# Two-layer attention, gated recurrence and mixture-of-experts network with modulated normalisation

A Trainium2 kernel in Tile, and a series of changes to it. Each change is traced through the code, then its result is given.

The kernel runs two layers, each made of `front` (modulated normalisation, attention, a gated recurrence and the output projection) and `moe` (routing and 16 experts). Layer 0 updates two streams of 256 rows, and layer 1 updates one. In `moe` every expert draws twelve weight slots from an iterator, four each for gate, up and down, and the loads are chained on the sync queue through `loads`. `route` scores the rows and ranks the chosen ones, `onehot` builds one-hot matrices, `gather` collects 32 rows per expert and stream, and `combine` adds the weighted results back into `X`. Semaphores are generated from the access history, and tiles that share a tag take that tag's buffers in the order of their first writes.

## The inputs

The reference program's inputs, by name, type and shape:

~~~text
x: float32 [1, 256, 1024]
c: float32 [1, 1024]
ctx: float32 [1, 256, 1024]
c_ctx: float32 [1024]
w_mod: float32 [2, 1024, 6144]
b_mod: float32 [2, 6144]
w_in: float32 [2, 1024, 5376]
attn_sink: float32 [2, 8]
hgrn_lb_fw: float32 [2, 512]
hgrn_lb_bw: float32 [2, 512]
hgrn_norm_g: float32 [2, 512]
w_branch_attn: float32 [2, 512, 1024]
w_branch_hgrn: float32 [2, 512, 1024]
w_out: float32 [2, 1024, 1024]
w_router: float32 [2, 1024, 16]
w_gate: float32 [2, 16, 1024, 1024]
w_up: float32 [2, 16, 1024, 1024]
w_down: float32 [2, 16, 1024, 1024]
ln_g: float32 [2, 2, 1024]
ln_b: float32 [2, 2, 1024]
~~~

## The kernel

This version passes the check below. Parts that the changes do not touch are left out, as marked.

~~~python
import itertools
import math
from contextlib import ExitStack
import numpy as np
import concourse.bass as bass
import concourse.tile as tile
from concourse import mybir
from concourse._compat import with_exitstack
F32 = mybir.dt.float32
F32R = mybir.dt.float32r
I32 = mybir.dt.int32
AF = mybir.ActivationFunctionType
ALU = mybir.AluOpType
AX = mybir.AxisListType
PSUM = bass.MemoryType.PSUM
D = 1024
KT = D // 128
DEPTH = 2
HEADS = 8
DH = 64
NE = 16
CAP = 32
FF = 1024
HH = 4
IN_DIM = 5376
EPS = 1e-6
ALPHA = (2 * DEPTH) ** 0.25
O_QA, O_KA, O_VA, O_QH, O_ZF, O_ZB, O_IH, O_GH, O_GA, O_GB = (
    0, 512, 640, 768, 1280, 1792, 2304, 2816, 3328, 4352)
C_ID, C_ROT, C_COS, C_SIN, C_WM, C_TRI, C_ONE, C_IOTA, C_SEL, C_SUM, C_END = (
    0, 128, 256, 512, 768, 1024, 1152, 1280, 1312, 1408, 1424)
NEG = -1.0e30
PRI = 100
CH = 150
SPOTS = 24
LATE = (8, 8)
WMP = 12
AHEAD = (2, 7)
EARLY = ((7,),(7,))
# ... lines 40 to 75 left out
def _dram(t, offset, pattern):
    return bass.AP(tensor=t.tensor, offset=t.offset + offset, ap=pattern)
def _view(t, offset, pattern):
    return bass.AP(tensor=t.tensor, offset=t.offset + offset, ap=[list(t.ap[0])] + pattern)
class HL:
    def __init__(self, hi, lo):
        self.hi, self.lo = hi, lo
    def __getitem__(self, k):
        return HL(self.hi[k], self.lo[k])
@with_exitstack
def tile_kernel(ctx, tc, x, c, ctx_in, c_ctx, w_mod, b_mod, w_in, attn_sink, lb_fw, lb_bw, norm_g,
# ... lines 87 to 89 left out
    def pool(stack, name, bufs=1, **kw):
        return stack.enter_context(tc.tile_pool(name=name, bufs=bufs, reuse_waits="tile", **kw))
    P = pool(ctx, "P")
    T = pool(ctx, "T")
    PS = ctx.enter_context(tc.tile_pool(name="PS", bufs=1, space=PSUM))
    def ps(tag, bufs):
        return PS.tile([128, 512], F32, name=tag, tag=tag, bufs=bufs)
    def acc():
        return ps("acc", 2)
    def tr():
        return ps("tr", 1)
    def hsb():
        return ps("hs", 1)
    def ob():
        return ps("o", 1)
    def mdb():
        return ps("md", 1)
    turn = [0]
    def tr3():
        turn[0] += 1
        return (tr, hsb, mdb)[turn[0] % 3]()
    def scb():
        return ps("sc", 2)
    def t2(name, tag="t2", bufs=2):
        return T.tile([128, 512], F32, name=name, tag=tag, bufs=bufs)
    def te(name):
        return t2(name, "te", 2)
    def tp(name):
        return t2(name, "tp", 1)
    def in_order(chain, ins):
        if chain:
            tc.add_manual_dep(ins.ins, chain[0].ins.name,
                              mybir.DependencyInfo(mybir.DependencyClass.NoSync, mybir.DependencyReason.DATA),
                              reason="order")
        chain[:] = [ins]
    def mm3(p, a, b, start, stop, **kw):
        mm(p, a.hi, b.hi, start=start, stop=False, **kw)
        mm(p, a.hi, b.lo, start=False, stop=False, **kw)
        mm(p, a.lo, b.hi, start=False, stop=stop, **kw)
# ... lines 129 to 132 left out
    cst = P.tile([128, C_END], F32, name="cst")
    in_order(first, nc.sync.dma_start(cst[:, :128], cst_d[:, :128]))
    ident = cst[:, C_ID:C_ID + 128]
    nhalf = P.tile([128, 8], F32, name="nhalf")
    nc.gpsimd.memset(nhalf, -0.5)
    neg = P.tile([128, 1], F32, name="neg")
# ... lines 139 to 141 left out
    ccol = P.tile([128, 16], F32, name="ccol")
    nc.vector.tensor_copy(ccol, pt[:, :16])
    scol = P.tile([128, KT, 32], F32, name="scol")
    nc.gpsimd.memset(scol, 0.0)
    sg = P.tile([128, 16], F32, name="sg")
# ... lines 147 to 149 left out
    msk = P.tile([128, 6, 32], I32, name="msk")
    nc.gpsimd.dma_start(msk.rearrange("p b c -> p (b c)"), msk_d)
    sink = P.tile([128, DEPTH, HEADS], F32, name="sink")
# ... lines 153 to 158 left out
    cols = P.tile([128, 24], F32, name="cols")
    nc.vector.tensor_copy(cols, pt[:, :24])
    ng = cols[:, 16:24]
    lbc = P.tile([128, 2, HH], F32, name="lbc")
    olb = P.tile([128, 2, HH], F32, name="olb")
    lt = P.tile([128, 4, 2, HH], F32, name="lt")
# ... lines 165 to 176 left out
    MT = {l: P.tile([128, 12, 4, 2], F32, name=f"modT{l}") for l in range(DEPTH)}
    BM = P.tile([128, DEPTH, 12, 4], F32, name="bmod")
# ... lines 179 to 186 left out
    def mod_cols(l, pm, a, q0, dq, ns):
        nc.vector.tensor_copy(a, pm[:, 0:256])
        pt = mdb()
        for m in range(2):
            nc.tensor.transpose(pt[:, 128 * m:128 * m + 128], a[:, 128 * m:128 * m + 128], ident)
        pv = pt[:, 0:256].rearrange("p (m q j r) -> p q j m r", m=2, q=2, j=2)
        for s in range(ns):
            for q in range(2):
                nc.vector.tensor_tensor(MT[l][:, q0 + dq * q, :, s].rearrange("p (j m) -> p j m", j=2), pv[:, q, :, :, s],
                                        BM[:, l, q0 + dq * q].rearrange("p (j m) -> p j m", j=2), op=ALU.add)
    def mod_first(M0, g):
        pm = mdb()
        for k in range(KT):
            w = M0.tile([128, 1024], F32, name="wmod", bufs=8)
            in_order(first, nc.sync.dma_start(w.rearrange("p (a n) -> p a n", a=2),
                                              _dram(w_mod, k * 128 * 6 * D + 512 * g, [[6 * D, 128], [D, 2], [1, 512]])))
            for j in range(4):
                mm(pm[32 * j:32 * j + 32, 0:256], scol[:, k, :], w[:, 256 * j:256 * j + 256],
                   start=(k == 0), stop=(k == KT - 1))
        mod_cols(0, pm, t2("row")[:, 0:256], g, 2, 2)
    def mod_steps(l, q0, ns):
        state = {}
        def load(k, md):
            w = md.tile([128, 1024], F32, name="wmod", tag="wmod", bufs=2)
            ins = nc.sync.dma_start(w, _dram(w_mod, l * D * 6 * D + k * 128 * 6 * D + 512 * q0, [[6 * D, 128], [1, 1024]]))
            if first:
                in_order(first[:], ins)
            state[k] = w
        def work(k, md):
            if k == 0:
                state["p"] = mdb()
            pm, w = state["p"], state.pop(k)
            for j in range(4):
                mm(pm[32 * j:32 * j + 32, 0:256], scol[:, k, :], w[:, 256 * j:256 * j + 256],
                   start=(k == 0), stop=(k == KT - 1))
            if k < KT - 1:
                return
            mod_cols(l, pm, md.tile([128, 256], F32, name="mrow", tag="mrow", bufs=1), q0, 1, ns)
        return [(lambda md, k=k: load(k, md), lambda md, k=k: work(k, md)) for k in range(KT)]
    def mcol(l, sec, k, s):
        return MT[l][:, 2 * sec + k // 4, k % 4, s:s + 1]
    def bcast_rows(l, sec, dst, S, after=()):
        for s in range(S):
            for h in range(2):
                p = tr3()
                for m in range(4):
                    ins = nc.tensor.transpose(p[:, 128 * m:128 * m + 128],
                                              MT[l][:, 2 * sec + h, m, s:s + 1].to_broadcast([128, 128]), ident)
                    if after:
                        in_order(list(after), ins)
                nc.scalar.copy(dst[:, s, 512 * h:512 * h + 512], p)
    pows = []
    def ln_stats(src, n):
        st = T.tile([128, 2, 6], F32, name="st", tag="st" + n, bufs=2)
        mv = T.tile([128, 3], F32, name="mv", tag="mv" + n, bufs=3)
        for h in range(2):
            nc.vector.bn_stats(st[:, h], src[:, 512 * h:512 * h + 512])
        nc.vector.bn_aggr(mv[:, 0:2], st)
        nc.vector.tensor_scalar(mv[:, 2:3], mv[:, 1:2], EPS, None, op0=ALU.add)
        pows.append(nc.gpsimd.tensor_tensor(mv[:, 2:3], mv[:, 2:3], nhalf[:, 0:1], op=ALU.pow))
        return mv[:, 0:1], mv[:, 2:3]
    def ln_plain(dst, src, act=False):
        mu, r = ln_stats(src, "p")
        if act:
            m = T.tile([128, 1], F32, name="mr", tag="mr", bufs=2)
            nc.gpsimd.tensor_tensor(m, mu, r, op=ALU.mult)
            pows.append(nc.gpsimd.tensor_tensor(m, m, neg, op=ALU.mult))
            nc.scalar.activation(dst, src, AF.Identity, bias=m, scale=r)
        else:
            nc.vector.tensor_scalar(dst, src, mu, r, op0=ALU.subtract, op1=ALU.mult)
    def ln_params(l, i, dst, after=None):
        for d, src in zip(dst, (ln_g, ln_b)):
            if after:
                in_order(after, nc.sync.dma_start(d, _dram(src, (2 * l + i) * D, [[0, 128], [1, D]])))
            else:
                nc.gpsimd.dma_start(d, _dram(src, (2 * l + i) * D, [[0, 128], [1, D]]))
    def ln_affine(dst, src, lnp, share=False):
        mu, r = ln_stats(src, "a")
        nc.vector.scalar_tensor_tensor(dst, src, mu, lnp[0], op0=ALU.subtract, op1=ALU.mult)
        if share:
            nc.scalar.mul(dst, dst, r)
            nc.gpsimd.tensor_add(dst, dst, lnp[1])
        else:
            nc.vector.scalar_tensor_tensor(dst, dst, r, lnp[1], op0=ALU.mult, op1=ALU.add)
    def transposed(xh, s, k, sink_fn, p):
        for j in range(2):
            for i in range(2):
                nc.tensor.transpose(p[:, 256 * j + 128 * i:256 * j + 128 * i + 128],
                                    xh(2 * s + i)[:, 128 * (k + j):128 * (k + j) + 128], ident)
        for j in range(2):
            sink_fn(k + j, p[:, 256 * j:256 * j + 256], j)
    def modulate(eng, o, i, l, sec_sh, sec_sc, k, s):
        if eng:
            nc.vector.tensor_scalar(o, i, mcol(l, sec_sc, k, s), mcol(l, sec_sh, k, s), op0=ALU.mult, op1=ALU.add)
        else:
            nc.scalar.activation(o, i, AF.Identity, bias=mcol(l, sec_sh, k, s), scale=mcol(l, sec_sc, k, s))
    def to_uT(l, uT, xh, streams, banks=None, ks=range(0, KT, 2)):
        for k in ks:
            for s in streams:
                u = te("u")
                def sink_fn(kk, p, j):
                    modulate(j, u[:, 256 * j:256 * j + 256], p, l, 0, 1, kk, s)
                transposed(xh, s, k, sink_fn, banks[(k // 2 + 2 * s) % 4]() if banks else (tr, hsb, scb, scb, ob, acc)[(k + s) % 6]())
                d = uT[:, k:k + 2, 256 * s:256 * s + 256]
                uv = u.rearrange("p (a b) -> p a b", a=2)
                nc.scalar.copy(d.hi, uv)
                sub = nc.vector.tensor_sub(d.lo, uv, d.hi)
        return sub
    XX = []
    ready = []
    sX, sZ = ExitStack(), ExitStack()
    def new_X():
        for i, v in enumerate((x, ctx_in)):
            XP = pool(sX if i else ctx, f"X{i}", side="right")
            xt = XP.tile([128, 2, D], F32, name=f"X{i}")
            nc.gpsimd.dma_start(xt, _dram(v, 0, [[D, 128], [128 * D, 2], [1, D]]))
            XX.extend(xt[:, j, :] for j in range(2))
        return XX
    def xh_first(s0):
        L = pool(s0, "L0")
        xh0 = L.tile([128, 4, D], F32, name="xh0")
        for t in range(4):
            xi = L.tile([128, D], F32, name="xi", bufs=4)
            nc.scalar.dma_start(xi, (x if t < 2 else ctx_in)[0, 128 * (t % 2):128 * (t % 2) + 128, :])
            ln_plain(xh0[:, t, :], xi)
        return lambda t: xh0[:, t, :]
    def front(l, fillers, X=None, finish=None):
        last = l == DEPTH - 1
        S = 1 if last else 2
        NT = 2 * S
        TQ = 128 * NT
# ... lines 318 to 320 left out
        RW = pool(st, f"RW{l}")
        WM = pool(st, f"WM{l}")
        sU, sC = ExitStack(), ExitStack()
        def raw(name):
            return RW.tile([128, 2048], F32, name=name, tag="raw", bufs=3 if last else 2)
# ... lines 326 to 331 left out
        def filler(f):
            if f:
                f[0](WM)
                behind.append(f[1])
            if len(behind) > 0 or not f and behind:
                behind.pop(0)(WM)
        def fill():
            todo[0] += 1
            while fillers and todo[1] * SPOTS < (todo[0] - 2) * nfill:
                filler(fillers.pop(0))
                todo[1] += 1
        H = pool(st, f"H{l}")
        U = pool(sU, f"U{l}")
        attnT = H.tile([128, 4, TQ], F32, name="attnT", tag="attnT")
        hgT = H.tile([128, 4, TQ], F32, name="hgT")
        qT = H.tile([128, 4, TQ], F32, name="qT", tag="qT")
        uT = HL(*(U.tile([128, KT, 512], F32R, name="uT" + n) for n in "hl"))
        def split(w, k, Z=None, busy=None):
            n = w.shape[1]
            hi = (Z or HLp).tile([128, 2048], F32R, name="wh", tag="wh", bufs=2)[:, :n]
            lo = (Z or HLp).tile([128, 2048], F32R, name="wl", tag="wl", bufs=2)[:, :n]
            for i, eng in enumerate((nc.gpsimd if busy else nc.vector, nc.gpsimd)):
                r = slice(n // 2 * i, n // 2 * i + n // 2)
                nc.scalar.copy(hi[:, r], w[:, r])
                ins = eng.tensor_sub(lo[:, r], w[:, r], hi[:, r])
                if busy:
                    in_order([busy], ins)
            return HL(*(v.rearrange("p (k n) -> p k n", k=k) for v in (hi, lo)))
        def cols_tile(*segs, busy=None):
            fill()
            w = raw("win")
            wv = w.rearrange("p (k n) -> p k n", k=KT)
            o = 0
            for off, n in segs:
                ins = nc.sync.dma_start(wv[:, :, o:o + n], _dram(w_in, wbase + off, [[IN_DIM, 128], [128 * IN_DIM, KT], [1, n]]))
                in_order(first[:], ins)
                o += n
            return split(w, KT, None, busy)
        def fm(w, j, n, p=None):
            p = acc() if p is None else p
            for k in range(KT):
                mm3(p[:, :n], w[:, k, 128 * j:128 * j + 128], uT[:, k, 0:n], k == 0, k == KT - 1)
            return p
        def hg_q(h, w, j):
            p = fm(w, j, TQ)
            q = C.tile([128, TQ], F32, name="qraw", bufs=2)
            sgt = t2("sgt")
            nc.scalar.activation(sgt[:, :TQ], p[:, :TQ], AF.Sigmoid)
            nc.vector.tensor_mul(q, p[:, :TQ], sgt[:, :TQ])
            return q
        def hg_z(h, d, w, j, K, F):
            p = fm(w, j, 512)
            nc.scalar.activation(F[:, d], p, AF.Sigmoid)
            nc.scalar.activation(K[:, d], p, AF.Sigmoid, scale=-1.0)
            if l > 0:
                dd = 1 - d
                nc.vector.tensor_scalar(F[:, d], F[:, d], olb[:, dd, h:h + 1], lbc[:, dd, h:h + 1],
                                        op0=ALU.mult, op1=ALU.add)
                nc.vector.tensor_scalar(K[:, d], K[:, d], olb[:, dd, h:h + 1], None, op0=ALU.mult)
        def hg_chain(h, q, K, F):
            Q = C.tile([128, 2, TQ], F32, name="Q")
            Dg = C.tile([128, NT, 32], F32, name="Dg")
            AT = C.tile([128, NT, 128], F32, name="AT", bufs=2)
            A1 = C.tile([128, S, 2, 128], F32, name="A1")
            A2 = C.tile([128, 2, 256], F32, name="A2")
            def mask(i):
                return msk[:, i, None, :].to_broadcast([128, NT, 32])
            def sums(Pr, sel, p, start, stop):
                pr = Pr.rearrange("p (t b u) -> p b t u", b=4, u=32)
                for b in range(4):
                    mm(p[32 * b:32 * b + 32, 0:32 * NT].rearrange("p (t u) -> p t u", u=32),
                       cst[:, C_SEL + 32 * sel:C_SEL + 32 * sel + 32], pr[:, b], start=start, stop=stop)
            def take(i, p):
                pv = p[:, :32 * NT].rearrange("p (t u) -> p t u", u=32)
                if i == 0:
                    nc.vector.tensor_tensor(Dg, pv, mask(0), op=ALU.mult)
                else:
                    nc.vector.copy_predicated(Dg, mask(i), pv)
# ... lines 410 to 417 left out
            def update(m):
                f, nf = Fm[0], 512 // m
                if m < 128:
# ... lines 421 to 425 left out
                    fn = C.tile([128, 2, nf // 2], F32, name=f"F{2 * m}")
# ... lines 427 to 447 left out
            for i, m in ((3, 4), (4, 8), (5, 16)):
                KM = tp("KM")[:, :TQ]
# ... lines 450 to 502 left out
        def hg_out(h, A, ihv):
# ... lines 504 to 514 left out
            hg = C.tile([128, TQ], F32, name="hg")
            nc.scalar.activation(hg, p[:, :TQ], AF.Square)
            r = T.tile([128, 4], F32, name="hr", tag="hr", bufs=2)[:, :NT]
# ... lines 518 to 524 left out
            nc.vector.scalar_tensor_tensor(hgT[:, h, :], p[:, :TQ], ng[:, 4 * l + h:4 * l + h + 1], hgT[:, h, :],
                                           op0=ALU.mult, op1=ALU.mult)
        def rope(dst, praw):
            qr = t2("qr")
            nc.scalar.copy(qr[:, 0:256], praw)
            p = tr()
            mm(p[:, :256], cst[:, C_ROT:C_ROT + 128], qr[:, 0:256], start=True, stop=True)
            nc.vector.tensor_tensor(qr[:, 256:512], p[:, :256], cst[:, C_SIN:C_SIN + 256], op=ALU.mult)
            nc.gpsimd.tensor_mul(qr[:, 0:256], qr[:, 0:256], cst[:, C_COS:C_COS + 256])
            nc.vector.tensor_add(dst, qr[:, 0:256], qr[:, 256:512])
        def attention(s, i2, qT, kT, va):
# ... lines 536 to 540 left out
            for g in range(2):
                eT = C.tile([128, 4, 4, 128], F32, name="eT")
                for i in range(4):
# ... lines 544 to 551 left out
                    v4 = T.tile([128, 6], F32, name="v4", tag="v4", bufs=4)
# ... lines 553 to 574 left out
        def chains():
            nonlocal C, kT, va, ihv
            C = pool(sC, f"C{l}")
            kT = C.tile([128, 4, 512], F32, name="kT")
            va = C.tile([128, 4, 128], F32, name="va")
            ihv = C.tile([128, 4, 512], F32, name="ihv")
        def blk_gate(h, w, j):
            p = fm(w, j, TQ)
            nc.scalar.activation(hgT[:, h, :], p[:, :TQ], AF.Sigmoid)
            nc.vector.tensor_mul(hgT[:, h, :], hgT[:, h, :], p[:, :TQ])
        def blk_ka(w, j):
            p = fm(w, j, 512)
            kr = t2("kr")
            rope(kr[:, 0:256], p[:, 0:256])
            nc.scalar.copy(kr[:, 256:512], p[:, 256:512])
            for g in range(2):
                for h in range(2):
                    (nc.scalar.copy if h else nc.vector.tensor_copy)(kT[64 * h:64 * h + 64, 2 * g + h, :],
                                                                     kr[64 * g:64 * g + 64, :])
        def blk_va(w, j):
            p = fm(w, j, 512)
            vr = t2("vr")
            nc.scalar.copy(vr, p)
            pt = tr()
            for t in range(4):
                nc.tensor.transpose(pt[:, 128 * t:128 * t + 128], vr[:, 128 * t:128 * t + 128], ident)
            nc.vector.tensor_copy(va.rearrange("p a b -> p (a b)"), pt)
        def blk_qa(i, w, j):
            p = fm(w, j, TQ)
            rope(qT[:, i, 0:256], p[:, 0:256])
            if S == 2:
                nc.scalar.copy(qT[:, i, 256:512], p[:, 256:512])
        def blk_ih(j, w):
            for t in range(4):
                p = acc()
                for k in range(KT):
                    mm3(p[:, :256], uT[:, k, 128 * t:128 * t + 128], w[:, k, :], k == 0, k == KT - 1)
                nc.scalar.copy(ihv[:, t, 256 * j:256 * j + 256], p[:, :256])
        def head_in(h):
            K = C.tile([128, 2, 512], F32, name="K", bufs=2)
            F = C.tile([128, 2, 512], F32, name="F", bufs=2)
# ... lines 616 to 622 left out
            with tc.high_priority(offset=CH):
                A = hg_chain(h, q, K, F)
            blk_gate(h, w, 1)
            return A
        def kv_in():
            nc.gpsimd.memset(kT[64:128, 0:4:2, :], 0.0)
            nc.gpsimd.memset(kT[0:64, 1:4:2, :], 0.0)
            w = cols_tile((O_KA, 256))
            blk_ka(w, 0)
            blk_va(w, 1)
        def q_in(i):
            w = cols_tile((O_QA + 256 * i, 256), busy=marks[i] if marks else None)
            for j in range(2):
                blk_qa(2 * i + j, w, j)
        def ih_in(i):
            blk_ih(i, cols_tile((O_IH + 256 * i, 256)))
# ... lines 639 to 656 left out
        def gate(b, n2):
            w = cols_tile(((O_GA, O_GB)[b] + 128 * n2, 256))
            for j in range(2):
                p = fm(w, j, TQ)
                v = H.tile([128, TQ], F32, name="sgs", tag="sgs", bufs=2 * ahead)
                nc.scalar.activation(v, p[:, :TQ], AF.Sigmoid)
                sgs[b, n2 + j] = v
        order = [(b, n2) for n2 in range(0, KT, 2) for b in range(2)]
        pending = list(order)
        def next_gate():
            gate(*pending.pop(0))
        att = lambda s, i: attention(s, i, qT, kT, va) if s < S else None
        A = {}
# ... lines 670 to 719 left out
        X = X or new_X()
        TG = TQ // 2
        yin = {}
        for g in (1, 0):
            Y = pool(sR, f"Y{g}{l}", side="right")
            yin[g] = HL(*(Y.tile([128, KT, TG], F32R, name="yin" + n) for n in "hl"))
        sG = ExitStack()
        G = pool(sG, f"G{l}", side="right")
        ah = []
        for b, src in enumerate((attnT, hgT)):
            v = HL(G.tile([128, 4, TQ], F32R, name=f"ah{b}h"),
                   H.tile([128, 4, TQ], F32R, name=f"ah{b}l", tag=("qT", "attnT")[b]))
# ... lines 732 to 757 left out
        def out_w(h, kh):
            w = raw("wo")
            nc.sync.dma_start(w.rearrange("p (k n) -> p k n", k=4),
                              _dram(w_out, l * D * D + 512 * kh * D + 512 * h, [[D, 128], [128 * D, 4], [1, 512]]))
            wo[h, kh] = split(w, 4, None if h else WO)
        for i, bn in enumerate(order):
            if 0 < i <= len(order) - ahead:
                next_gate()
                if i == len(order) - ahead:
                    sU.close()
                    WO = pool(st, f"WO{l}")
# ... lines 769 to 772 left out
        for h in range(2):
            for kh in range(2):
                if (h, kh) not in wo:
                    out_w(h, kh)
        while fillers or behind:
            filler(fillers.pop(0) if fillers else None)
        g1b = raw("g1b").rearrange("p (s n) -> p s n", s=2)
        bcast_rows(l, 2, g1b, S)
        lnp = raw("lnp").rearrange("p (s n) -> p s n", s=2)
        lnp = (lnp[:, 0, :], lnp[:, 1, :])
        ln_params(l, 0, lnp)
        for t, h in ((0, 0), (1, 0), (0, 1), (1, 1), (2, 0), (3, 0), (2, 1), (3, 1)) if S == 2 else ((0, 0), (0, 1), (1, 0), (1, 1)):
            p = acc()
            hs = slice(512 * h, 512 * h + 512)
            g, o = divmod(128 * t, TG)
            for k in range(KT):
                mm3(p, yin[g][:, k, o:o + 128], wo[h, k // 4][:, k % 4, :], k == 0, k == KT - 1)
            nc.vector.tensor_mul(p, p, g1b[:, t // 2, hs])
            nc.vector.scalar_tensor_tensor(X[t][:, hs], X[t][:, hs], ALPHA, p, op0=ALU.mult, op1=ALU.add)
            if h:
                ln_affine(X[t], X[t], lnp)
        while late or behind:
            filler(late.pop(0) if late else None)
        return X, sR, st
    def moe(l, X, M, slots):
        last = l == DEPTH - 1
        S = 1 if last else 2
        NT = 2 * S
        loads = []
        def eload(src, e):
            ts = []
            for h in range(4):
                w = next(slots)()
                w = w.rearrange("p (k n) -> p k n", k=2)
                in_order(loads, nc.sync.dma_start(w, _dram(src, (l * NE + e) * D * FF + 256 * h * FF, [[FF, 128], [128 * FF, 2], [1, FF]])))
                ts.append(w)
            return ts
        def wrow(ts, k):
            return ts[k // 2][:, k % 2]
        xh, xs = M["xh"], M["xs"]
        wr = tp("wr").rearrange("p (s k e) -> p s k e", s=2, k=KT)
        wraw = t2("wraw")[:, :KT * 32].rearrange("p (k e) -> p k e", e=32)
        nc.gpsimd.memset(wraw, 0.0)
        nc.gpsimd.dma_start(wraw[:, :, 0:NE], _dram(w_router, l * D * NE, [[NE, 128], [128 * NE, KT], [1, NE]]))
        pl = tr()
        bcol = T.tile([128, 2], F32, name="bcol", tag="bcol")
        for s in range(S):
            for h in range(2):
                nc.gpsimd.tensor_tensor(wr[:, s, 4 * h:4 * h + 4], wraw[:, 4 * h:4 * h + 4],
                                        MT[l][:, 8 + h, :, s, None].to_broadcast([128, 4, 32]), op=ALU.mult)
            for k in range(KT):
                j = k % 4
                mm(pl[32 * j:32 * j + 32, s:s + 1], wraw[:, k], MT[l][:, 6 + k // 4, j, s:s + 1], start=(k == j), stop=(k > j))
        nc.vector.tensor_copy(bcol[:, 0:S], pl[:, 0:S])
        iota = cst[:, None, None, C_IOTA:C_IOTA + CAP].to_broadcast([128, 2, 4, CAP])
        def route(s):
            pb = hsb if s else tr
            pl = pb()
            aff = T.tile([128, 2, NE], F32, name="aff", tag="aff", bufs=2)
            wk = t2("wk")[:NE, :]
            afT, wk = wk[:, 0:256], wk[:, 256:512]
            for i in range(2):
                t = 2 * s + i
                ln_plain(xh[:, t, :], X[t], i == 0)
                for h in range(2):
                    p = scb()
                    for m in range(4):
                        nc.tensor.transpose(p[:, 128 * m:128 * m + 128], xh[:, t, 512 * h + 128 * m:512 * h + 128 * m + 128], ident)
                    u = te("u2")
                    (nc.vector.tensor_copy if h else nc.scalar.copy)(u, p)
                    for m in range(4):
                        mm(pl[32 * m:32 * m + 32, 128 * i:128 * i + 128], wr[:, s, 4 * h + m], u[:, 128 * m:128 * m + 128],
                           start=(h == 0), stop=(h == 1))
                lT = te("lT")[:, :128]
                nc.vector.tensor_scalar(lT, pl[:, 128 * i:128 * i + 128], bcol[:, s:s + 1], None, op0=ALU.add)
                o = pl[:, 256 + NE * i:256 + NE * i + NE]
                mm(o, lT, cst[:, C_SUM:C_SUM + NE], start=True, stop=True)
                r4 = T.tile([128, 4], F32, name="r4", tag="r4", bufs=2)
                nc.vector.tensor_reduce(r4[:, 0:1], o, axis=AX.X, op=ALU.max, negate=True)
                nc.scalar.activation(aff[:, i], o, AF.Exp, bias=r4[:, 0:1], accum_out=r4[:, 1:2])
                nc.vector.reciprocal(r4[:, 2:3], r4[:, 1:2])
                nc.vector.tensor_scalar(aff[:, i], aff[:, i], r4[:, 2:3], None, op0=ALU.mult)
                pt = ob()
                nc.tensor.transpose(pt[:NE, :128], aff[:, i, :], ident)
                nc.vector.tensor_copy(afT[:, 128 * i:128 * i + 128], pt[:NE, :128])
            mx = T.tile([NE, 8], F32, name="mx", tag="mx", bufs=2)
            cur = afT
            for _ in range(CAP // 8):
                nc.vector.max(mx, cur)
                nc.vector.match_replace(wk, mx, cur, -1.0)
                cur = wk
            nc.vector.tensor_scalar(afT, wk, 0.0, None, op0=ALU.is_lt)
            nc.vector.tensor_tensor_scan(wk, afT, afT, 0.0, op0=ALU.add, op1=ALU.max)
            nc.vector.tensor_mul(wk, wk, afT)
            pt = pb()
            for i in range(2):
                nc.tensor.transpose(pt[:, NE * i:NE * i + NE], wk[:, 128 * i:128 * i + 128], ident[:NE, :NE])
            mk = T.tile([128, 2, NE], F32, name="mk", tag="mk", bufs=2)
            return aff, mk, pt[:, :2 * NE].rearrange("p (i e) -> p i e", i=2)
        OHs = {}
        def onehot(gi, s):
            if s == 0:
                OHs[gi % 2] = late["OH"] if gi % 2 else OH
            mk = rt[s][1 if gi else 2]
            nc.vector.tensor_tensor(OHs[gi % 2][:, 2 * s:2 * s + 2], iota,
                                    mk[:, :, 4 * gi:4 * gi + 4, None].to_broadcast([128, 2, 4, CAP]), op=ALU.is_equal)
            if gi == 0:
                nc.vector.tensor_copy(*rt[s][1:])
        def weights(gi, s):
            OW = t2("OW")[:, :256].rearrange("p (i e c) -> p i e c", i=2, c=CAP)
            nc.gpsimd.tensor_tensor(OW, OHs[gi % 2][:, 2 * s:2 * s + 2],
                                    rt[s][0][:, :, 4 * gi:4 * gi + 4, None].to_broadcast([128, 2, 4, CAP]), op=ALU.mult)
            pt = tr3()
            for i in range(2):
                nc.tensor.transpose(pt[:, 128 * i:128 * i + 128], OW[:, i].rearrange("p e c -> p (e c)"), ident)
            nc.vector.tensor_copy(M["oT"][:, s, :], pt[:, :256])
        def gather(gi, s, after=()):
            for k4 in range(0, KT, 4):
                p = tr3() if gi else (ob, acc)[k4 // 4]()
                for k in range(k4, k4 + 4):
                    for i in range(2):
                        t = 2 * s + i
                        ins = mm(p[:, 128 * (k - k4):128 * (k - k4) + 128], xh[:, t, 128 * k:128 * k + 128],
                                 OHs[gi % 2][:, t].rearrange("p e c -> p (e c)"), start=(i == 0), stop=(i == 1))
                        if after:
                            in_order(list(after), ins)
                for k in range(k4, k4 + 4):
                    modulate(k % 2, xs[:, k, :, 32 * s:32 * s + 32],
                             p[:, 128 * (k - k4):128 * (k - k4) + 128].rearrange("p (e c) -> p e c", c=CAP), l, 3, 4, k, s)
        rt = []
        for s in range(S):
            with tc.high_priority(offset=PRI):
                rt.append(route(s))
        OH = tp("OH")[:, :256 * S].rearrange("p (t e c) -> p t e c", e=4, c=CAP)
        for s in range(S):
            onehot(0, s)
            gather(0, s)
        def combine(gi, s):
            for t in range(2 * s, 2 * s + 2):
                for hh in range(2):
                    hs = slice(512 * hh, 512 * hh + 512)
                    p = tr3() if gi < 3 or s == 0 else (scb, hsb)[hh]()
                    mm(p, M["oT"][:, s, 128 * (t % 2):128 * (t % 2) + 128], Y[:, s, hs], start=True, stop=True)
                    if gi == 0:
                        ins = nc.vector.scalar_tensor_tensor(X[t][:, hs], X[t][:, hs], ALPHA, p, op0=ALU.mult, op1=ALU.add)
                    else:
                        ins = nc.vector.tensor_add(X[t][:, hs], X[t][:, hs], p)
                    if ready:
                        in_order(list(ready), ins)
        G = 2 if S == 2 else 4
        MW = 128 // G
        NW = FF // G
        NB = NW // 128
        for gi in range(4):
            for e4 in range(4):
                e = 4 * gi + e4
                wg = eload(w_gate, e)
                wu = eload(w_up, e)
                wd = eload(w_down, e)
                pg, pu = acc(), acc()
                for w, p in ((wg, pg), (wu, pu)):
                    for k in range(KT):
                        for j in range(G):
                            ins = mm(p[MW * j:MW * j + MW, :NW], xs[:, k, e4, :], wrow(w, k)[:, NW * j:NW * j + NW],
                                     start=(k == 0), stop=(k == KT - 1))
                    if e == 0 and w is wg:
                        begun = [ins]
                if e4 == 3 and gi < 3:
                    for s in range(S):
                        onehot(gi + 1, s)
                        gather(gi + 1, s, begun)
                h = t2("h")[:, :NW]
                nc.scalar.activation(h, pg[:, :NW], AF.Silu)
                nc.vector.tensor_mul(h, h, pu[:, :NW])
                pt = scb()
                for m in range(NB):
                    nc.tensor.transpose(pt[:, 128 * m:128 * m + 128], h[:, 128 * m:128 * m + 128], ident)
                hT = t2("hT")[:, :NW]
                nc.scalar.copy(hT, pt[:, :NW])
                py = ob()
                for kt in range(KT):
                    j, m = kt // NB, kt % NB
                    for dj in range(G):
                        mm(py[MW * dj:MW * dj + MW, :NW], hT[:, 128 * m + MW * j:128 * m + MW * j + MW],
                           wrow(wd, kt)[:, NW * dj:NW * dj + NW], start=(kt == 0), stop=(kt == KT - 1))
                if e == 0:
                    late = M["late"]()
                    Y, g2 = late["Y"], late["g2"]
                    p = tr3()
                    for dj in range(G):
                        for s in range(S):
                            r = MW * dj + 32 * s
                            for m in range(NB):
                                q = NB * dj + m
                                ins = mm(p[r:r + 32, 128 * m:128 * m + 128], MT[l][:, 10 + q // 4, q % 4, s:s + 1].to_broadcast([128, 32]),
                                         ident, start=True, stop=True, skip_group_check=True)
                                in_order(list(begun), ins)
                    nc.scalar.copy(g2, p[:, :NW])
                if e4 == 1:
                    for s in range(S):
                        weights(gi, s)
                for dj in range(G):
                    for s in range(S):
                        r = MW * dj + 32 * s
                        o = Y[32 * e4:32 * e4 + 32, s, NW * dj:NW * dj + NW]
                        nc.vector.tensor_tensor(o, py[r:r + 32, :NW], g2[r:r + 32], op=ALU.mult)
            if gi < 3:
                for s in range(S):
                    combine(gi, s)
        lnp = M["lnp"]()
        ln_params(l, 1, lnp, loads)
        def finish(s):
            combine(3, s)
            for t in range(2 * s, 2 * s + 2):
                ln_affine(X[t], X[t], lnp)
        return finish
    fillers = []
    for q0 in (4, 6, 8, 10):
        fillers += mod_steps(0, q0, 2)
    for q0 in (0, 2):
        fillers += mod_steps(1, q0, 2)
    X, sR, st = front(0, fillers)
    sR.close()
    st.close()
    def moe_pools(l, st, S, zones, right=()):
        M, slots, once = {}, [], []
        shapes = {"xh": [2 * S, D], "OH": [2 * S, 4, CAP], "xs": [KT, 4, 32 * S], "oT": [S, 256], "pad": [1280]}
        rest = {"g2": [256 * S], "OH": [2 * S, 4, CAP], "Y": [S, D]}
        parts = []
        for z, names in enumerate((right,) + zones if right else zones):
            Z = pool(sZ, f"ZR{l}", side="right") if names is right else pool(st, f"Z{l}{z}")
            for n in names:
                if isinstance(n, int):
                    for i in range(n):
                        w = 2304 if z == 2 + (right != ()) else 2048
                        slots.append(lambda Z=Z, i=i, w=w: Z.tile([128, w], F32, name=f"w{i}", tag=f"w{i}")[:, :2048])
                elif n not in shapes:
                    once.append(lambda Z=Z, n=n: Z.tile([128, 2048], F32, name="w" + n, tag=n))
                    parts.append((n, lambda Z=Z, n=n: Z.tile([128, 2048], F32, name=n, tag=n)))
                else:
                    M[n] = Z.tile([128] + shapes[n], F32, name=n, tag=n)
                    if n == ("xh" if l else "xs"):
                        M["lnp"] = lambda Z=Z, n=n: (lambda v: (v[:, 0], v[:, 1]))(Z.tile([128, 2, D], F32, name="lnp", tag=n))
        def late():
            got = {}
            for names, new in parts:
                t, o = new(), 0
                for n in names.split():
                    w = math.prod(rest[n])
                    got[n] = t[:, o:o + w]
                    if len(rest[n]) == 2:
                        got[n] = got[n].rearrange("p (a b) -> p a b", a=rest[n][0])
                    elif len(rest[n]) == 3:
                        got[n] = got[n].rearrange("p (a b c) -> p a b c", a=rest[n][0], b=rest[n][1])
                    o += w
            return got
        M["late"] = late
        return M, slots, once
    with ExitStack() as st:
        M, s, once = moe_pools(0, st, 2, ([4], [2], [1], [3], ["g2 OH", 3], ["xh", 3]), ("Y", "xs", "oT"))
        a, b, c = s[7:10] + s[13:16], s[10:13], s[0:6]
        d = a + b[:2] + c[2:6] + b[2:] + c[:2]
        finish = moe(0, XX, M, itertools.chain(a, once[1:], b, once[:1], c,
                                               itertools.cycle(d[:WMP] + s[6:7] + d[WMP:])))
    X, sR, st = front(1, sum((mod_steps(1, q0, 1) for q0 in (4, 6, 8, 10)), []), XX, finish)
    sR.close()
    st.close()
    with ExitStack() as st:
        M, s, once = moe_pools(1, st, 1, ([4], [3], [1], ["xh", "xs", "oT", "pad", 1], [4], [4], [1], [1], ["Y g2 OH"]))
        moe(1, XX, M, itertools.cycle(s[13:17] + s[7:9] + s[17:19] + s[9:13] + s[0:7]))(0)
    for t in range(2):
        nc.sync.dma_start(out[0, 128 * t:128 * t + 128, :], XX[t])
_INS = ['x', 'c', 'ctx', 'c_ctx', 'w_mod', 'b_mod', 'w_in', 'attn_sink', 'hgrn_lb_fw', 'hgrn_lb_bw',
        'hgrn_norm_g', 'w_branch_attn', 'w_branch_hgrn', 'w_out', 'w_router', 'w_gate', 'w_up', 'w_down',
        'ln_g', 'ln_b']
_OUTS = [((1, 256, 1024), 'float32')]
def kernel(**inputs):
    import numpy as _np
    import concourse.bacc as _bacc
    import concourse.tile as _tile
    from concourse import mybir as _mybir
    from concourse.bass_utils import run_bass_kernel_spmd as _run
    nc = _bacc.Bacc("TRN2", target_bir_lowering=False, num_devices=1)
    arrays, args = {}, []
    named = [(n, _np.ascontiguousarray(inputs[n])) for n in _INS]
    cst, msk = _shape_tables()
    named += [("cst", cst), ("msk", msk)]
    for name, a in named:
        arrays[f"in_{name}_dram"] = a
        args.append(nc.dram_tensor(f"in_{name}_dram", a.shape, _mybir.dt.from_np(a.dtype), kind="ExternalInput").ap())
    for i, (shape, dtype) in enumerate(_OUTS):
        dt = _mybir.dt.from_np(_np.dtype(dtype))
        args.append(nc.dram_tensor(f"out_{i}_dram", shape, dt, kind="ExternalOutput").ap())
    with _tile.TileContext(nc, schedule_with_timeline_sim=True) as tc:
        tile_kernel(tc, *args)
    r = _run(nc, [arrays], core_ids=[0])
    got = tuple(r.results[0][f"out_{i}_dram"] for i in range(len(_OUTS)))
    return got[0]
~~~

## The check

Each version is built for the chip and then run in the instruction-level simulator with its race detector on. The run must end, and the outputs must be finite and agree with the reference within bounds. A version can fail by a data race (a PSUM bank conflict among them), a semaphore race, a deadlock, NaN or inf, wrong values, a read of memory that it has not written, or a refusal by the build. The simulator fills memory that was never written with NaN and refuses most reads of bytes that still belong to an earlier tile. Tile gives a tile its slot at its first write; tiles of one tag take their slots in the order in which the code first writes them, while other ready work may be reordered; a deadlock over slots is found when the kernel is built.

## Change 1, to the kernel above

~~~diff
--- before.py
+++ after.py
@@ -809,8 +809,7 @@
             return ts
         def wrow(ts, k):
             return ts[k // 2][:, k % 2]
-        xh, xs = M["xh"], M["xs"]
-        wr = tp("wr").rearrange("p (s k e) -> p s k e", s=2, k=KT)
+        xh, xs, wr = M["xh"], M["xs"], M["wr"]
         wraw = t2("wraw")[:, :KT * 32].rearrange("p (k e) -> p k e", e=32)
         nc.gpsimd.memset(wraw, 0.0)
         nc.gpsimd.dma_start(wraw[:, :, 0:NE], _dram(w_router, l * D * NE, [[NE, 128], [128 * NE, KT], [1, NE]]))
@@ -843,7 +842,7 @@
                     for m in range(4):
                         mm(pl[32 * m:32 * m + 32, 128 * i:128 * i + 128], wr[:, s, 4 * h + m], u[:, 128 * m:128 * m + 128],
                            start=(h == 0), stop=(h == 1))
-                lT = te("lT")[:, :128]
+                lT = tp("lT")[:, :128]
                 nc.vector.tensor_scalar(lT, pl[:, 128 * i:128 * i + 128], bcol[:, s:s + 1], None, op0=ALU.add)
                 o = pl[:, 256 + NE * i:256 + NE * i + NE]
                 mm(o, lT, cst[:, C_SUM:C_SUM + NE], start=True, stop=True)
@@ -872,7 +871,7 @@
         OHs = {}
         def onehot(gi, s):
             if s == 0:
-                OHs[gi % 2] = late["OH"] if gi % 2 else OH
+                OHs[gi % 2] = M["OH"][:, gi % 2]
             mk = rt[s][1 if gi else 2]
             nc.vector.tensor_tensor(OHs[gi % 2][:, 2 * s:2 * s + 2], iota,
                                     mk[:, :, 4 * gi:4 * gi + 4, None].to_broadcast([128, 2, 4, CAP]), op=ALU.is_equal)
@@ -956,18 +955,8 @@
                         mm(py[MW * dj:MW * dj + MW, :NW], hT[:, 128 * m + MW * j:128 * m + MW * j + MW],
                            wrow(wd, kt)[:, NW * dj:NW * dj + NW], start=(kt == 0), stop=(kt == KT - 1))
                 if e == 0:
-                    late = M["late"]()
-                    Y, g2 = late["Y"], late["g2"]
-                    p = tr3()
-                    for dj in range(G):
-                        for s in range(S):
-                            r = MW * dj + 32 * s
-                            for m in range(NB):
-                                q = NB * dj + m
-                                ins = mm(p[r:r + 32, 128 * m:128 * m + 128], MT[l][:, 10 + q // 4, q % 4, s:s + 1].to_broadcast([128, 32]),
-                                         ident, start=True, stop=True, skip_group_check=True)
-                                in_order(list(begun), ins)
-                    nc.scalar.copy(g2, p[:, :NW])
+                    Y, g2b = M["Y"](), M["g2"]()
+                    bcast_rows(l, 5, g2b, S, begun)
                 if e4 == 1:
                     for s in range(S):
                         weights(gi, s)
@@ -975,7 +964,7 @@
                     for s in range(S):
                         r = MW * dj + 32 * s
                         o = Y[32 * e4:32 * e4 + 32, s, NW * dj:NW * dj + NW]
-                        nc.vector.tensor_tensor(o, py[r:r + 32, :NW], g2[r:r + 32], op=ALU.mult)
+                        nc.vector.tensor_tensor(o, py[r:r + 32, :NW], g2b[r:r + 32, s, NW * dj:NW * dj + NW], op=ALU.mult)
             if gi < 3:
                 for s in range(S):
                     combine(gi, s)
@@ -996,9 +985,8 @@
     st.close()
     def moe_pools(l, st, S, zones, right=()):
         M, slots, once = {}, [], []
-        shapes = {"xh": [2 * S, D], "OH": [2 * S, 4, CAP], "xs": [KT, 4, 32 * S], "oT": [S, 256], "pad": [1280]}
-        rest = {"g2": [256 * S], "OH": [2 * S, 4, CAP], "Y": [S, D]}
-        parts = []
+        shapes = {"xh": [2 * S, D], "OH": [2, 2 * S, 4, CAP], "xs": [KT, 4, 32 * S], "wr": [S, KT, 32], "oT": [S, 256],
+                  "g2": [S, D], "Y": [S, D], "pad": [512]}
         for z, names in enumerate((right,) + zones if right else zones):
             Z = pool(sZ, f"ZR{l}", side="right") if names is right else pool(st, f"Z{l}{z}")
             for n in names:
@@ -1006,31 +994,22 @@
                     for i in range(n):
                         w = 2304 if z == 2 + (right != ()) else 2048
                         slots.append(lambda Z=Z, i=i, w=w: Z.tile([128, w], F32, name=f"w{i}", tag=f"w{i}")[:, :2048])
-                elif n not in shapes:
+                elif n in ("g2", "Y", "Yg2"):
                     once.append(lambda Z=Z, n=n: Z.tile([128, 2048], F32, name="w" + n, tag=n))
-                    parts.append((n, lambda Z=Z, n=n: Z.tile([128, 2048], F32, name=n, tag=n)))
+                    if n != "Yg2":
+                        M[n] = lambda Z=Z, n=n: Z.tile([128] + shapes[n], F32, name=n, tag=n)
+                        continue
+                    two = []
+                    M["Y"] = lambda Z=Z, n=n: two.append(Z.tile([128, 2] + shapes["Y"], F32, name=n, tag=n)) or two[0][:, 0]
+                    M["g2"] = lambda: two[0][:, 1]
                 else:
                     M[n] = Z.tile([128] + shapes[n], F32, name=n, tag=n)
                     if n == ("xh" if l else "xs"):
                         M["lnp"] = lambda Z=Z, n=n: (lambda v: (v[:, 0], v[:, 1]))(Z.tile([128, 2, D], F32, name="lnp", tag=n))
-        def late():
-            got = {}
-            for names, new in parts:
-                t, o = new(), 0
-                for n in names.split():
-                    w = math.prod(rest[n])
-                    got[n] = t[:, o:o + w]
-                    if len(rest[n]) == 2:
-                        got[n] = got[n].rearrange("p (a b) -> p a b", a=rest[n][0])
-                    elif len(rest[n]) == 3:
-                        got[n] = got[n].rearrange("p (a b c) -> p a b c", a=rest[n][0], b=rest[n][1])
-                    o += w
-            return got
-        M["late"] = late
         return M, slots, once
     with ExitStack() as st:
-        M, s, once = moe_pools(0, st, 2, ([4], [2], [1], [3], ["g2 OH", 3], ["xh", 3]), ("Y", "xs", "oT"))
-        a, b, c = s[7:10] + s[13:16], s[10:13], s[0:6]
+        M, s, once = moe_pools(0, st, 2, ([4], [2], [1], [3, "OH", "wr"], ["g2", 3], ["xh", 2]), ("Y", "xs", "oT"))
+        a, b, c = s[7:10] + s[13:15], s[10:13], s[0:6]
         d = a + b[:2] + c[2:6] + b[2:] + c[:2]
         finish = moe(0, XX, M, itertools.chain(a, once[1:], b, once[:1], c,
                                                itertools.cycle(d[:WMP] + s[6:7] + d[WMP:])))
@@ -1038,7 +1017,7 @@
     sR.close()
     st.close()
     with ExitStack() as st:
-        M, s, once = moe_pools(1, st, 1, ([4], [3], [1], ["xh", "xs", "oT", "pad", 1], [4], [4], [1], [1], ["Y g2 OH"]))
+        M, s, once = moe_pools(1, st, 1, ([4], [3], [1], ["xh", "OH", "xs", "wr", "oT", "pad", 1], [4], [4], [1], [1], ["Yg2"]))
         moe(1, XX, M, itertools.cycle(s[13:17] + s[7:9] + s[17:19] + s[9:13] + s[0:7]))(0)
     for t in range(2):
         nc.sync.dma_start(out[0, 128 * t:128 * t + 128, :], XX[t])
~~~

The change moves wr and both OH buffers into pool tiles, puts lT on tag tp, fills a full-width g2b through bcast_rows, and drops one weight slot. Two things are to be checked: whether every written tile of tag tp can take its single buffer beside the remaining OH = tp("OH") line, and whether wY and wg2 are fully read before Y and g2b take their slots.

In the printed lines tag `tp`, with one buffer, is requested by `KM`, `lT` and `OH`. `KM` is a local of `hg_chain`, and `front(l)` is traced before the `moe` of its layer. `route` makes two `lT` tiles per stream; each is written by one `tensor_scalar` and read by the next instruction, `mm(o, lT, ...)`, which needs nothing traced later. So each `lT` frees the buffer for the next. `wr` is now `M["wr"]`, and `onehot` binds `M["OH"][:, gi % 2]`. The tile of `OH = tp("OH")` is never written or read, and a slot comes only with a first write, so it takes none.

In layer 0 the iterator yields `a` (5), `wg2`, `b` (3), `wY`, `c` (6). Expert 0's `wg` takes loads 1-4, `wu` 5-8 and `wd` 9-12, so `wg2` is load 6, read by the `pu` matmuls, and `wY` is load 10, read by the `py` matmuls. Both loops precede `Y, g2b = M["Y"](), M["g2"]()`, so both slots wait only on reads traced earlier. Layer 1 draws no `once` slot.

Verdict: it passes the check.

Result: the version passed the check.

## Change 2, on top of change 1

~~~diff
--- before.py
+++ after.py
@@ -809,7 +809,8 @@
             return ts
         def wrow(ts, k):
             return ts[k // 2][:, k % 2]
-        xh, xs, wr = M["xh"], M["xs"], M["wr"]
+        xh, xs = M["xh"], M["xs"]
+        wr = tp("wr").rearrange("p (s k e) -> p s k e", s=2, k=KT)
         wraw = t2("wraw")[:, :KT * 32].rearrange("p (k e) -> p k e", e=32)
         nc.gpsimd.memset(wraw, 0.0)
         nc.gpsimd.dma_start(wraw[:, :, 0:NE], _dram(w_router, l * D * NE, [[NE, 128], [128 * NE, KT], [1, NE]]))
@@ -902,7 +903,6 @@
         for s in range(S):
             with tc.high_priority(offset=PRI):
                 rt.append(route(s))
-        OH = tp("OH")[:, :256 * S].rearrange("p (t e c) -> p t e c", e=4, c=CAP)
         for s in range(S):
             onehot(0, s)
             gather(0, s)
~~~

The change allocates wr from tag tp again instead of taking M["wr"], and deletes the line that makes OH from that tag. Two things are to be checked: whether wr has had its last read when the first lT takes the single buffer of tag tp, and whether the M["wr"] tile that moe_pools still makes can stay unwritten.

`wr = tp("wr")` is written by the gpsimd multiplies before `route`, and it holds the one buffer of tag `tp` until its last read. Those reads are `mm(pl[...], wr[:, s, 4 * h + m], ...)`: 16 for each stream's two passes over `i` at 8 a pass, 32 in layer 0. `lT = tp("lT")` is first written after the `wr` matmuls of pass 0 of stream 0, with 8 reads traced and 24 to come. The `tensor_scalar` that writes it therefore waits for `wr`.

Eight of those 24 are pass 1 of the same route. They write `pl[..., 128:256]`, in the bank whose first 128 columns that `tensor_scalar` reads earlier in the code. One bank's accesses stay in code order, so pass 1 waits for `lT`, `lT` waits for `wr`, and `wr` waits for pass 1. The two `u2` tiles of pass 1 keep both `te` buffers, so `route(1)` cannot supply its reads either.

`M["wr"]` is made by `moe_pools` but neither written nor read, so it takes no slot and plays no part. The build deadlocks on tag `tp`.

Verdict: it deadlocks.

Result: the version deadlocked.

~~~text
DeadlockException: Deadlock detected!
Tile lT_4464 (needed by I-4465, InstTensorScalarPtr from kernel.py::847) is waiting for a slot of tag 'tp' of pool 'T' (bufs=1); all of that tag's slots are held by wr_4401.
Tile u2_4551 (needed by I-4552, InstTensorCopy from kernel.py::842) is waiting for a slot of tag 'te' of pool 'T' (bufs=2); all of that tag's slots are held by u2_4488, u2_4499.
Tile w0_4815 (needed by I-4816, InstDMACopy from kernel.py::807) is waiting for a slot of tag 'w0' (without tag= or offset=, a tile's tag is its name) of pool 'Z04' (bufs=1); all of that tag's slots are held by w0_4692.
Tile sc_4587 (needed by I-4588, InstMatmult from kernel.py::840) is waiting for a slot of tag 'sc' (without tag= or offset=, a tile's tag is its name) of pool 'PS' (bufs=2); all of that tag's slots are held by sc_4546, sc_4557.
[cut]
~~~

## Change 3, on top of change 1

This one passes the check and is taken as given; later changes start from it.

~~~diff
--- before.py
+++ after.py
@@ -902,7 +902,6 @@
         for s in range(S):
             with tc.high_priority(offset=PRI):
                 rt.append(route(s))
-        OH = tp("OH")[:, :256 * S].rearrange("p (t e c) -> p t e c", e=4, c=CAP)
         for s in range(S):
             onehot(0, s)
             gather(0, s)
~~~

## Change 4, on top of change 3

~~~diff
--- before.py
+++ after.py
@@ -262,7 +262,12 @@
                 nc.gpsimd.dma_start(d, _dram(src, (2 * l + i) * D, [[0, 128], [1, D]]))
     def ln_affine(dst, src, lnp, share=False):
         mu, r = ln_stats(src, "a")
-        nc.vector.scalar_tensor_tensor(dst, src, mu, lnp[0], op0=ALU.subtract, op1=ALU.mult)
+        if isinstance(src, list):
+            for h in range(2):
+                hs = slice(512 * h, 512 * h + 512)
+                nc.vector.scalar_tensor_tensor(dst[:, hs], src[h], mu, lnp[0][:, hs], op0=ALU.subtract, op1=ALU.mult)
+        else:
+            nc.vector.scalar_tensor_tensor(dst, src, mu, lnp[0], op0=ALU.subtract, op1=ALU.mult)
         if share:
             nc.scalar.mul(dst, dst, r)
             nc.gpsimd.tensor_add(dst, dst, lnp[1])
@@ -809,7 +814,8 @@
             return ts
         def wrow(ts, k):
             return ts[k // 2][:, k % 2]
-        xh, xs, wr = M["xh"], M["xs"], M["wr"]
+        xh, xs = M["xh"], M["xs"]
+        wr = M["oT"].rearrange("p s (k e) -> p s k e", k=KT)
         wraw = t2("wraw")[:, :KT * 32].rearrange("p (k e) -> p k e", e=32)
         nc.gpsimd.memset(wraw, 0.0)
         nc.gpsimd.dma_start(wraw[:, :, 0:NE], _dram(w_router, l * D * NE, [[NE, 128], [128 * NE, KT], [1, NE]]))
~~~

The change lets ln_affine accept a list of two halves as src, and makes wr a view of M["oT"] instead of the tile M["wr"]. Two things are to be checked: whether every src passed to ln_affine suits both ln_stats and the branch it takes, and whether the last read of wr in route precedes the first write of M["oT"] in weights.

The printed calls of `ln_affine`, in `front` and in `finish`, pass `X[t]` as `src`. `new_X` fills that list with slices `xt[:, j, :]`, each an access pattern of 1024 columns. `ln_stats` cuts it as `src[:, 512 * h:512 * h + 512]`, which suits it, and `isinstance(src, list)` is false, so these calls take the `else` branch with the same single `scalar_tensor_tensor` as in the version it starts from.

`M["oT"]` has `[S, 256]` columns, and 256 = 8 x 32, so the view has the shape that `wr` needs. Two gpsimd multiplies per stream write all 256 columns, and each `route` reads them in 16 matmuls. Both routes are traced before the expert loop, and `weights(0, s)` first writes `M["oT"][:, s, :]` at expert 1. The view and `M["oT"]` are one tile, so that write is an ordinary write after read and waits for the matmuls, which need nothing from `weights`. `combine` reads `oT` only after it is rewritten. Tag `oT` has this one tile, so no slot changes hands, and `M["wr"]` is unused here.

Verdict: it passes the check.

Result: the version passed the check.
